# Block of four gated branches, memory cross-attention and a feed-forward network

A Trainium2 kernel in raw Bass, and a series of changes to it. Each change is traced through the code, then its result is given.

The kernel keeps activations in SBUF with features on partitions and all 1088 tokens along the free dimension. SP streams weight slabs, Pool takes part in splitting them into high and low parts, and PE forms each product from three split terms in one of two PSUM sets. ACT and DVE drain these sets, with ACT computing sigmoids, squares, roots and high parts, and DVE the sums, reciprocals and low parts. In each of the two phases of `residual_tiles` DVE accumulates the squares of the eight residual tiles in `tmp[0]`, and PE sums them over partitions with a matmul against ones. Explicit semaphores order the engines: `ready` and `drained` count the PSUM sets by parity, while counters such as `gated` and `sumsq` guard the shared tiles `tmp[0]` to `tmp[2]`.

## The inputs

The reference program's inputs, by name, type and shape:

~~~text
x_prompt: float32 [1, 1024, 1024]
x_sample: float32 [8, 8, 1024]
state_pool: float32 [1, 8, 15, 512]
state_sconv: float32 [1, 8, 2, 512]
state_cconv: float32 [1, 8, 30, 512]
cache_mem_k: float32 [1, 8, 256, 4, 256]
cache_mem_v: float32 [1, 8, 256, 4, 256]
mem_prompt: float32 [1, 256, 1024]
norm_mix_g: float32 [1, 1024]
w_in: float32 [1, 1024, 8192]
pool_w: float32 [1, 4, 128, 128]
pool_scale: float32 [1, 512]
sconv_w: float32 [1, 3, 512]
sgu_ln_g: float32 [1, 512]
sgu_ln_b: float32 [1, 512]
sgu_w: float32 [1, 4, 128, 128]
sgu_b: float32 [1, 4, 128]
cconv_w: float32 [1, 31, 512]
cconv_b: float32 [1, 512]
cconv_ln_g: float32 [1, 512]
cconv_ln_b: float32 [1, 512]
w_branch: float32 [1, 4, 512, 1024]
b_gate: float32 [1, 4, 1024]
w_mix_out: float32 [1, 1024, 1024]
norm_x_g: float32 [1, 1024]
norm_mem_g: float32 [1, 1024]
w_xq: float32 [1, 1024, 1024]
w_xk: float32 [1, 1024, 1024]
w_xv: float32 [1, 1024, 1024]
w_xo: float32 [1, 1024, 1024]
norm_ffn_g: float32 [1, 1024]
w_ff1: float32 [1, 1024, 4096]
w_ff2: float32 [1, 4096, 1024]
norm_f_g: float32 [1024]
~~~

## The kernel

This version passes the check below. Parts that the changes do not touch are left out, as marked.

~~~python
from contextlib import ExitStack
import numpy as np
import concourse.bass as bass
from concourse import mybir
F32 = mybir.dt.float32
F32R = mybir.dt.float32r
ALU = mybir.AluOpType
ACT = mybir.ActivationFunctionType
AX_X = mybir.AxisListType.X
P = 128
D_MODEL = 1024
SEQ = 1024
DEC_B, DEC_L = 8, 8
N_SAMPLE = DEC_B * DEC_L
T = SEQ + N_SAMPLE
W_BR = 512
KT = D_MODEL // P
CT = W_BR // P
N_MEM = 256
MT = N_MEM // P
HEADS = 4
HEAD_DIM = D_MODEL // HEADS
D_FF = 4 * D_MODEL
EPS = 1e-6
POOL_H, SCONV_H, CCONV_H = 15, 2, 30
SCONV_K, CCONV_K = 3, 31
TOK_TILES = [(i * P, min(P, T - i * P)) for i in range(9)]
CW = 364
CHUNKS = [(0, CW), (CW, CW), (2 * CW, T - 2 * CW)]
TAIL = SEQ - 2 * CW
VA_CCW, VA_SCW, VA_PSC, VA_CCB, VA_LNG, VA_LNB, VA_N = 0, 31, 34, 35, 36, 37, 38
VB_MIX, VB_X, VB_FFN, VB_MEM, VB_GATE, VB_N = 0, 2, 4, 6, 8, 16
TILE = T * 4
REGION = KT * TILE
EXT_D = CCONV_H + SEQ + DEC_B * (CCONV_H + DEC_L)
EXT_A = POOL_H + SEQ + DEC_B * (POOL_H + DEC_L)
EXT_B = SCONV_H + SEQ + DEC_B * (SCONV_H + DEC_L)
IN_A, IN_BH, IN_BB, IN_BC, IN_CU, IN_CV, IN_DA, IN_DB, IN_G = 0, 4, 8, 12, 16, 20, 24, 28, 32
BRANCHES = [2, 0, 1, 3]
S_CV = 0
S_D = S_CV + 4
S_CU = S_D + 16
S_A = S_CU + 12
S_B = S_A + 4
S_GATE = S_B + 12
S_MIX = S_GATE + 48
S_Q = S_MIX + 8
S_XO = S_Q + 8
S_FF = S_XO + 8
S_END = S_FF + 64
N_P0 = 0
N_CV = 11
N_D = N_CV + 4
N_CU = N_D + 8
N_A = N_CU + 8
N_B = N_A + 8
N_GATE = N_B + 14
N_MIX = N_GATE + 64
N_Q = N_MIX + 8
N_XO = N_Q + 9
N_FF = N_XO + 8
N_END = N_FF + 65
AUX_ORDER = (["vec", "ws", "pl", "cc", "x0", "x1", "x2", "x3", "v0a", "v0b", "x4", "x5", "v1a", "v1b",
              "x6", "x7", "v2a", "v2b", "x8", "v3a", "v3b", "K0", "K1", "tail_d", "V0", "V1", "tail_a", "tail_b"]
             + [f"y{m}{h}" for m in range(KT) for h in "ab"])
AUX = {name: n for n, name in enumerate(AUX_ORDER)}
RING_XT, RING_C, RING_A, RING_B, RING_D = 0, 9, 13, 17, 21
RING_OF = {2: RING_C, 0: RING_A, 1: RING_B, 3: RING_D}
TAPS_D, TAPS_CU, TAPS_A, TAPS_B = [4, 12, 12, 12], 8, 4, [18, 18, 0, 0]
assert sum(TAPS_D) + 4 * TAPS_CU + 4 * TAPS_A + sum(TAPS_B) == CT * CCONV_K
class Chain:
    def __init__(self, eng, sem):
        self.eng, self.sem, self.n, self.i, self.per = eng, sem, 0, None, 0
    def link(self, ins):
        self.n += 1
        ins.then_inc(self.sem, 1)
        self.eng.wait_ge(self.sem, self.n if self.i is None else self.i * self.per + self.n)
    def enter(self, i, per):
        self.i, self.per, self.start = i, per, self.n
    def leave(self, count):
        assert self.n - self.start == self.per, (self.n - self.start, self.per)
        self.i = None
        self.n = self.start + self.per * count
def build(nc, a, o, scratch):
    ctx = ExitStack()
    with ctx:
        _build(nc, a, o, scratch, ctx)
def _build(nc, a, o, scratch, ctx):
    base = nc.sbuf_base + (-nc.sbuf_base) % 32
    def at(name, shape, offset, dt=F32):
        return nc.alloc_sbuf_tensor_at(name, shape, dt, offset=base + offset)
    def S(name):
        return ctx.enter_context(nc.semaphore(name))
    Q = [REGION * i for i in range(5)]
# ... lines 95 to 179 left out
    PS = ctx.enter_context(nc.psum_tensor("PS", [P, 8, 512], F32))
    def pset(n):
        return PS[:, 3 * (n % 2):3 * (n % 2) + 3, :]
    def flat(ap):
        return ap.rearrange("p a b -> p (a b)")
    def spans(ap):
        return [ap[:, 0:2 * CW].rearrange("p (c n) -> p c n", c=2), ap[:, 2 * CW:T]]
    def pspans(n):
        s = pset(n)
        return [s[:, 0:2, 0:CW], s[:, 2, 0:T - 2 * CW]]
    def pieces(ap):
        return [ap[:, 0:2 * CW].rearrange("p (c n) -> p c n", c=2), ap[:, 2 * CW:SEQ],
                ap[:, SEQ:T].rearrange("p (b l) -> p b l", b=DEC_B)]
    def ppieces(n):
        s = pset(n)
        return [s[:, 0:2, 0:CW], s[:, 2, 0:TAIL],
                s[:, 2, TAIL:TAIL + N_SAMPLE].rearrange("p (b l) -> p b l", b=DEC_B)]
    def epieces(ext, head):
        return [ext[:, head:head + 2 * CW].rearrange("p (c n) -> p c n", c=2), ext[:, head + 2 * CW:head + SEQ],
                eseq(ext, head, head)]
    def eseq(ext, head, first):
        s = ext[:, head + SEQ:head + SEQ + DEC_B * (head + DEC_L)].rearrange("p (b l) -> p b l", b=DEC_B)
        return s[:, :, first:first + DEC_L]
    def eheads(ext, head):
        s = ext[:, head + SEQ:head + SEQ + DEC_B * (head + DEC_L)].rearrange("p (b l) -> p b l", b=DEC_B)
        return s[:, :, 0:head]
    def vb(row, kt):
        return vec_b[:, 4 * row + kt:4 * row + kt + 1]
    def vbd(row, kt):
        return vec_b[:, bass.ds(kt + 4 * row, 1)]
    def va(row, ct):
        return vec_a[:, 4 * row + ct:4 * row + ct + 1]
# ... lines 212 to 215 left out
    w_hi_done, w_split, w_begun = S("w_hi_done"), S("w_split"), S("w_begun")
    act_step, dve_step, pool_step = S("act_step"), S("dve_step"), S("pool_step")
    ident_ready, ones_ready, zeros_ready = S("ident_ready"), S("ones_ready"), S("zeros_ready")
    x_in = [S(f"x_in{i}") for i in range(4)]
# ... lines 220 to 233 left out
    stage_in, br_hi_done, br_lo_done = S("stage_in"), S("br_hi_done"), S("br_lo_done")
    gated, mv_hi_done, mv_lo_done = S("gated"), S("mv_hi_done"), S("mv_lo_done")
    xres_in = [S(f"xres_in{i}") for i in range(4)]
    scaled, xs_hi_done, xs_lo_done, res_sq, sumsq = (
        S("scaled"), S("xs_hi_done"), S("xs_lo_done"), S("res_sq"), S("sumsq"))
    r_var, r_std, r_ready = S("r_var"), S("r_std"), S("r_ready")
    kv_in = [S(f"kv_in{i}") for i in range(4)]
# ... lines 241 to 263 left out
    def x_rows(t):
        if t < 8:
            return x_prompt[P * t:P * t + P, :]
        return x_sample if t == 8 else mem[P * (t - 9):P * (t - 8), :]
    def x_height(t):
        return N_SAMPLE if t == 8 else P
    def hsplit(t):
        if t < 9:
            t0, tw = TOK_TILES[t]
            return h_hi[:, :, t0:t0 + tw], h_lo[:, :, t0:t0 + tw]
        m0 = (t - 9) * P
        return mem_hi[:, :, m0:m0 + P], mem_lo[:, :, m0:m0 + P]
    def stage_of(q):
        return vring[:, 1, :] if q == 0 else tmp[0][:, :]
    SETUP = 16 * 17
    block = ctx.enter_context(nc.Block())
    @block.sync
    def _(sp):
        def slab(z, src, i=None, per=0, kts=KT):
            zz = z if i is None else i * per + z
            if i is not None or z >= 2:
                sp.wait_ge(w_split, zz - 1)
            dst = w_raw[:, z % 2, :].rearrange("p (k n) -> p k n", k=kts)
            sp.dma_start(dst, src).then_inc(w_in_dram[z % 2], 16)
        def load_x(n, t):
            if n >= 4:
                m = n - 4
                if m < 11:
                    sp.wait_ge(xn_ready, m + 1)
                else:
                    sp.wait_ge(aux_ready, AUX[f"x{m - 11}"] + 1)
            sp.dma_start(xring[0:x_height(t), n % 4, :], x_rows(t)).then_inc(x_in[n % 4], 16)
# ... lines 296 to 331 left out
        for q, k in enumerate(BRANCHES):
# ... lines 333 to 335 left out
            else:
                with sp.Fori(0, 2) as i:
                    gate_slabs(q, k, i)
        def square(z0, w, m0, m1):
            with sp.Fori(0, (m1 - m0) // 2) as i:
                for j in range(2):
                    col = sp.snap(i * 2 * P + (m0 + j) * P)
                    slab(z0 + m0 + j, w[:, :, bass.ds(col, P)], i, 2)
        square(S_MIX, w_sq["w_mix_out"], 0, 2)
        n = N_GATE + 62
# ... lines 346 to 351 left out
        def kv_load(n):
            if n < 2:
                src = kv_dram[n]
            else:
                name = "cache_mem_k" if n < 10 else "cache_mem_v"
                src = a[name][0, (n - 2) % 8].rearrange("m h d -> m (h d)")
            sp.dma_start(kvring[:, n % 4, :].rearrange("p (m d) -> p m d", m=MT),
                         src.rearrange("(m p) d -> p m d", p=P)).then_inc(kv_in[n % 4], 16)
        n = N_Q + 8
        sp.wait_ge(ready[n % 2], n // 2 + 1)
        sp.wait_ge(kv_stored, 8 * 16)
# ... lines 363 to 376 left out
        for c in range(4):
            square(S_FF + 16 * c, w_sq["w_ff1"][:, :, c * D_MODEL:(c + 1) * D_MODEL], 0, 8)
            square(S_FF + 16 * c + 8, w_ff2[c], 0, 8)
        n = N_FF + 16 * 3 + 8
        sp.wait_ge(ready[n % 2], n // 2 + 1)
        sp.dma_start(gf[:, :], a["norm_f_g"].unsqueeze(0).broadcast_to([P, D_MODEL])).then_inc(gf_in, 16)
# ... lines 383 to 389 left out
    def _(pool):
        chain = Chain(pool, pool_step)
        pool.wait_ge(ones_ready, 1)
        chain.link(nc.gpsimd.memset(ident[:, :], 0.0))
        nc.gpsimd.affine_select(out=ident[:, :], in_=ident[:, :], compare_op=ALU.not_equal, fill=1.0, base=0,
                                pattern=[[-1, P]], channel_multiplier=1).then_inc(ident_ready, 1)
        chain.link(nc.gpsimd.memset(bd_raw[:, :, :], 0.0))
        pool.wait_ge(pool_step, 2)
        for b in range(DEC_B):
# ... lines 399 to 430 left out
    def _(pe):
        tr = nc.tensor.transpose
        mmul = nc.tensor.matmul
        def take(n, i=None, per=0):
            if i is None:
                if n >= 2:
                    pe.wait_ge(drained[n % 2], n // 2)
            else:
                pe.wait_ge(drained[n % 2], i * (per // 2) + n // 2)
        def take_aux(name):
            if AUX[name] > 0:
                pe.wait_ge(aux_drained, AUX[name])
        def terms(slot, ofs, r_hi, r_lo):
            wh, wl = w_hi[:, slot, ofs:ofs + P], w_lo[:, slot, ofs:ofs + P]
            return ((wh, r_hi), (wh, r_lo), (wl, r_hi))
        def product(n, z, r_hi, r_lo, i=None, per_n=0, per_z=0, kts=KT, ofs=None, wait_slab=True, arrive=None):
            take(n, i, per_n)
            if wait_slab:
                pe.wait_ge(w_split, z + 1 if i is None else i * per_z + z + 1)
            acc = pset(n)
            first = wait_slab
            for kt in range(kts):
                if arrive is not None:
                    pe.wait_ge(arrive[0], arrive[1] + kt + 1)
                o0 = kt * P if ofs is None else ofs(kt)
                for e, (w, r) in enumerate(terms(z % 2, o0, r_hi, r_lo)):
                    for c, (c0, cw) in enumerate(CHUNKS):
                        mm = mmul(acc[:, c, 0:cw], w, r[:, kt, c0:c0 + cw],
                                  start=(kt == 0 and e == 0), stop=(kt == kts - 1 and e == 2))
                        if first:
                            mm.then_inc(w_begun, 1)
                            first = False
            mm.then_inc(ready[n % 2], 1)
        def ones_sum(n, tiles, wait):
            take(n)
            pe.wait_ge(*wait)
            for c, (c0, cw) in enumerate(CHUNKS):
                for j, tl in enumerate(tiles):
                    mm = mmul(pset(n)[:, c, 0:cw], ones[:, 0:1].broadcast_to([P, P]), tl[:, c0:c0 + cw],
                              start=(j == 0), stop=(j == len(tiles) - 1))
            mm.then_inc(ready[n % 2], 1)
# ... lines 472 to 497 left out
        def v_transposed(g):
            take_aux(f"v{g}a")
            pe.wait_ge(drained[(N_CV + g) % 2], (N_CV + g) // 2 + 1)
            for t in range(8):
                mm = tr(flat(PS[:, 6:8, :])[:, t * P:(t + 1) * P], vring[:, g % 2, t * P:(t + 1) * P], ident[:, :])
            mm.then_inc(aux_ready, 1)
            take_aux(f"v{g}b")
            tr(PS[0:N_SAMPLE, 6, 0:P], vring[:, g % 2, SEQ:T], ident[:, :]).then_inc(aux_ready, 1)
        def tails(name, head, count):
            take_aux(name)
            pe.wait_ge(tails_ready, count)
            for ct in range(CT):
                tr(PS[0:N_SAMPLE, 6, ct * P:(ct + 1) * P], tailbuf[:, ct, CCONV_H:], ident[:, :])
                mm = tr(PS[0:head, 7, ct * P:(ct + 1) * P], tailbuf[:, ct, 0:head], ident[:, :])
            mm.then_inc(aux_ready, 1)
# ... lines 513 to 575 left out
        for g in range(CT):
            product(N_A + 2 * g, S_A + g, h_hi, h_lo)
            n = N_A + 2 * g + 1
            take(n)
            pe.wait_ge(pool_in_ready, g + 1)
            for c, (c0, cw) in enumerate(CHUNKS):
                mm = mmul(pset(n)[:, c, 0:cw], pool_wt[:, g, :], pooled[:, c0:c0 + cw], start=True, stop=True)
            mm.then_inc(ready[n % 2], 1)
        tails("tail_a", POOL_H, 2 * CT)
        n = N_B
        for ct in range(CT):
            for j in range(3):
                product(n, S_B + 3 * ct + j, h_hi, h_lo)
                n += 1
            if ct == 1:
                ones_sum(n, [slots_d[:, c, 0:T] for c in range(CT)], (conv_done, CT))
                n += 1
            if ct == 2:
                ones_sum(n, [tmp[2]], (dn_acc, CT - 1))
                n += 1
        tails("tail_b", SCONV_H, 3 * CT)
        for q in range(4):
            bh, bl = br_hi[q % 2], br_lo[q % 2]
            with pe.Fori(0, 2) as i:
                pe.wait_ge(br_lo_done, 4 * q + 4)
                for pair in range(2):
                    z = S_GATE + 12 * q + 3 * pair
                    n = N_GATE + 16 * q + 4 * pair
                    for j in range(2):
                        product(n + j, z + j, h_hi, h_lo, i, 8, 6)
                    for j in range(2):
                        product(n + 2 + j, z + 2, bh, bl, i, 8, 6, kts=CT,
                                ofs=lambda kt, j=j: (2 * kt + j) * P, wait_slab=(j == 0))
        def products(n0, z0, m0, m1, r_hi, r_lo):
            with pe.Fori(0, (m1 - m0) // 2) as i:
                for j in range(2):
                    product(n0 + m0 + j, z0 + m0 + j, r_hi, r_lo, i, 2, 2)
        product(N_MIX, S_MIX, mv_hi, mv_lo, arrive=(mv_lo_done, 0))
        product(N_MIX + 1, S_MIX + 1, mv_hi, mv_lo)
        products(N_MIX, S_MIX, 2, 8, mv_hi, mv_lo)
        product(N_Q, S_Q, xs_hi, xs_lo, arrive=(xs_lo_done, 0))
        ones_sum(N_Q + 1, [tmp[0]], (sumsq, KT + 1))
        product(N_Q + 2, S_Q + 1, xs_hi, xs_lo)
        products(N_Q + 1, S_Q, 2, 8, xs_hi, xs_lo)
        for st in range(2):
            n = N_Q + 8 - (N_Q + 8 - st) % 2
            pe.wait_ge(drained[st], n // 2 + 1)
        pe.wait_ge(kv_in[0], 16)
        for g in range(4):
            if g >= 2:
                pe.wait_ge(at_kl, g - 1)
            for kk in range(2):
                for mt in range(MT):
                    kt = 2 * g + kk
                    mm = tr(PS[:, 4 + g % 2, (2 * kk + mt) * P:(2 * kk + mt + 1) * P],
                            kvring[:, 0, mt * D_MODEL + kt * P:mt * D_MODEL + (kt + 1) * P], ident[:, :])
            mm.then_inc(at_t, 1)
        pe.wait_ge(at_kl, 4)
        pe.wait_ge(mv_lo_done, 2 * KT)
        def score(u):
            h, tk = u // 8, u % 8
            if u >= 4:
                pe.wait_ge(e_ready, u - 3)
            for dt in range(2):
                d = 2 * h + dt
                for e, (q_, k_) in enumerate(((mv_hi, kt_hi), (mv_lo, kt_hi), (mv_hi, kt_lo))):
                    mm = mmul(PS[:, u % 4, 0:N_MEM], q_[:, d, tk * P:(tk + 1) * P], k_[:, d, :],
                              start=(dt == 0 and e == 0), stop=(dt == 1 and e == 2))
            mm.then_inc(sc_ready, 1)
        for u in range(3):
            score(u)
        for u in range(32):
            if u + 3 < 32:
                score(u + 3)
            pe.wait_ge(p_ready, u + 1)
            if u >= 2:
                pe.wait_ge(pt_lo_done, u - 1)
            for mt in range(MT):
                mm = tr(PS[:, 4 + u % 2, mt * P:(mt + 1) * P], probs[:, u % 4, mt * P:(mt + 1) * P], ident[:, :])
            mm.then_inc(pt_ready, 1)
            if u % 4 == 3:
                G, h = u // 4, u // 8
                pe.wait_ge(pt_lo_done, u + 1)
# ... lines 659 to 684 left out
                pe.wait_ge(ks_d, b)
            for kt in range(KT):
                for mt in range(MT):
                    mm = tr(PS[:, kt // 2, (2 * (kt % 2) + mt) * P:(2 * (kt % 2) + mt + 1) * P],
                            kvring[:, n % 4, mt * D_MODEL + kt * P:mt * D_MODEL + (kt + 1) * P], ident[:, :])
            mm.then_inc(ks_t, 1)
            if b == 0:
                pe.wait_ge(o_lo, 16)
                pe.wait_ge(pt_lo_done, 32)
            else:
                sample_scores(b - 1)
        sample_scores(DEC_B - 1)
        pe.wait_ge(sm_p, 1)
        for j in range(2 * HEADS):
            mm = tr(PS[:, 0, j * N_SAMPLE:(j + 1) * N_SAMPLE], p_s[:, j * P:(j + 1) * P],
                    ident[0:N_SAMPLE, 0:N_SAMPLE])
        mm.then_inc(sm_t, 1)
        for b in range(DEC_B):
            n = 10 + b
            pe.wait_ge(kv_in[n % 4], 16 * (n // 4 + 1))
            if b == 0:
                pe.wait_ge(sm_pt, 1)
            for h in range(HEADS):
                for mt in range(MT):
                    j = 2 * h + mt
                    v0 = mt * D_MODEL + h * HEAD_DIM
                    mm = mmul(PS[0:N_SAMPLE, 4 + h, 0:HEAD_DIM], ptm[:, b, j * N_SAMPLE:(j + 1) * N_SAMPLE],
                              kvring[:, n % 4, v0:v0 + HEAD_DIM], start=(b == 0 and mt == 0),
                              stop=(b == 7 and mt == 1))
            mm.then_inc(so_ready, 1)
        pe.wait_ge(so_copied, 1)
        for kt in range(KT):
            mm = tr(PS[:, 1, kt * N_SAMPLE:(kt + 1) * N_SAMPLE], p_s[:, kt * P:(kt + 1) * P],
                    ident[0:N_SAMPLE, 0:N_SAMPLE])
        mm.then_inc(so_t, 1)
        pe.wait_ge(so_lo, 1)
        products(N_XO, S_XO, 0, 8, mv_hi, mv_lo)
        for c in range(4):
            n1, n2, z = N_FF + 16 * c + 1, N_FF + 16 * c + 9, S_FF + 16 * c
            if c == 0:
                product(N_FF, z, xs_hi, xs_lo, arrive=(xs_lo_done, KT))
                ones_sum(N_FF + 1, [tmp[0]], (sumsq, 2 * KT + 2))
                product(n1 + 1, z + 1, xs_hi, xs_lo)
                products(n1, z, 2, 8, xs_hi, xs_lo)
            else:
                products(n1, z, 0, 8, xs_hi, xs_lo)
            product(n2, z + 8, mv_hi, mv_lo, arrive=(hid_ready, KT * c))
            product(n2 + 1, z + 9, mv_hi, mv_lo)
            if c < 3:
                products(n2, z + 8, 2, 8, mv_hi, mv_lo)
        def y_transposed(m):
            n = N_FF + 16 * 3 + 9 + m
            take_aux(f"y{m}a")
            pe.wait_ge(drained[n % 2], n // 2 + 1)
            for t in range(8):
                mm = tr(flat(PS[:, 6:8, :])[:, t * P:(t + 1) * P], x_res[:, m, t * P:(t + 1) * P], ident[:, :])
            mm.then_inc(aux_ready, 1)
            take_aux(f"y{m}b")
            tr(PS[0:N_SAMPLE, 6, 0:P], x_res[:, m, SEQ:T], ident[:, :]).then_inc(aux_ready, 1)
        for m in range(KT):
            if m >= 2:
                product(N_FF + 57 + m, S_FF + 56 + m, mv_hi, mv_lo)
            if m >= 1:
                y_transposed(m - 1)
        y_transposed(KT - 1)
    @block.scalar
    def _(act):
        chain = Chain(act, act_step)
        def copy(out, in_, **kw):
            return nc.scalar.activation(out, in_, ACT.Copy, **kw)
        def wait_ready(n, i=None, per=0):
            act.wait_ge(ready[n % 2], n // 2 + 1 if i is None else i * (per // 2) + n // 2 + 1)
        def drain(n, out, func=ACT.Copy, **kw):
            wait_ready(n)
            for s, d in zip(pspans(n), spans(out)):
                ins = nc.scalar.activation(d, s, func, **kw)
            ins.then_inc(drained[n % 2], 1)
        def load(dst, src, sem):
            act.dma_start(dst, src, allow_slow_non_contiguous=True).then_inc(sem, 16)
        def ring_free(k):
            if k >= 2:
                act.wait_ge(outs[k % 2], 16 * (k // 2))
        for name, row in (("cconv_w", VA_CCW), ("sconv_w", VA_SCW)):
# ... lines 768 to 786 left out
        def token_hi(t):
            n = N_P0 + t
            act.wait_ge(drained[n % 2], n // 2 + 1)
            if t >= 1:
                act.wait_ge(hlo_done, t)
            hi, lo = hsplit(t)
            copy(hi, fbuf[:, t % 2, 0:KT * x_height(t)].rearrange("p (k n) -> p k n", k=KT)).then_inc(hhi_done, 1)
# ... lines 794 to 825 left out
        def x_out(t):
            act.wait_ge(aux_ready, AUX[f"x{t}"] + 1)
            ring_free(t)
            t0, tw = TOK_TILES[t]
            copy(oring[:, t % 2, 0:KT * tw], flat(PS[:, 6:8, :])[:, 0:KT * tw]).then_inc(aux_drained, 1)
            act.wait_ge(aux_drained, AUX[f"x{t}"] + 1)
            act.dma_start(xt_dram[:, :, t0:t0 + tw].rearrange("k p t -> p k t"),
                          oring[:, t % 2, 0:KT * tw].rearrange("p (k t) -> p k t", k=KT)).then_inc(outs[t % 2], 16)
        def v_rows(g):
            act.wait_ge(aux_ready, AUX[f"v{g}a"] + 1)
            copy(v_tok[:, 0:8, g * P:(g + 1) * P],
                 flat(PS[:, 6:8, :]).rearrange("p (t c) -> p t c", t=8)).then_inc(aux_drained, 1)
            act.wait_ge(aux_ready, AUX[f"v{g}b"] + 1)
            copy(v_tok[0:N_SAMPLE, 8, g * P:(g + 1) * P], PS[0:N_SAMPLE, 6, 0:P]).then_inc(aux_drained, 1)
        def store_ring(k, dst, ready_sem, count):
            act.wait_ge(ready_sem, count)
            act.dma_start(dst, oring[:, k % 2, :]).then_inc(outs[k % 2], 16)
# ... lines 843 to 936 left out
        for ct in range(CT):
            if ct >= 1:
                act.wait_ge(drained[(n - 2) % 2], (n - 2) // 2 + 1)
            drain(n, b_h[:, :])
            if ct == 0:
                store_rows("tail_a", tail_a, POOL_H, DEC_L, o["new_pool_prompt"], o["new_pool_sample"])
            stage_load(ct)
            stage_hi(ct)
            n += 3
            if ct >= 1:
                store_ring(RING_B + ct - 1, br_dram[1, ct - 1], ring_full, ct)
            if ct == 1:
                n += 1
                act.wait_ge(dn_mean, 1)
                for c in range(CT):
                    if c >= 2:
                        act.wait_ge(dn_acc, c - 1)
                    nc.scalar.activation(tmp[2 if c == 0 else 0][:, :], slots_d[:, c, 0:T],
                                         ACT.Square).then_inc(dn_sq, 1)
            if ct == 2:
                n += 1
                act.wait_ge(dn_var, 1)
                nc.scalar.activation(tmp[2][:, :], tmp[2][:, :], ACT.Sqrt).then_inc(dn_std, 1)
        store_ring(RING_B + 3, br_dram[1, 3], ring_full, CT)
        for ct in range(CT):
            k = RING_D + ct
            act.wait_ge(dn_y, ct + 1)
            ring_free(k)
            nc.scalar.activation(oring[:, k % 2, :], slots_d[:, ct, 0:T], ACT.Silu, bias=va(VA_LNB, ct),
                                 scale=va(VA_LNG, ct)).then_inc(dn_out, 1)
            store_ring(k, br_dram[3, ct], dn_out, ct + 1)
        store_rows("tail_b", tail_b, SCONV_H, SCONV_H, o["new_sconv_prompt"], o["new_sconv_sample"])
        act.wait_ge(state_out, 16 * (2 + 9 + 1 + 9 + 9))
        for j in range(2):
            act.wait_ge(outs[j], 16 * len(range(j, 25, 2)))
        for q, k in enumerate(BRANCHES):
            with act.Fori(0, 2) as i:
                for mm_ in range(4):
                    pair, j = mm_ // 2, mm_ % 2
                    n = N_GATE + 16 * q + 4 * pair + j
                    m0 = 8 * q + mm_
                    act.wait_ge(gated, i * 4 + (m0 if m0 else 1))
                    wait_ready(n, i, 8)
                    g_t = tmp[1 + j]
                    for s, d in zip(pspans(n), spans(g_t)):
                        ins = nc.scalar.activation(d, s, ACT.Sigmoid,
                                                   bias=vec_b[:, bass.ds(i * 4 + (4 * VB_GATE + 8 * k + mm_), 1)])
                    ins.then_inc(drained[n % 2], 1)
                    if q < 3:
                        u = 4 * (q + 1) + mm_ // 2
                        if j == 0:
                            stage_load(u, i)
                        else:
                            stage_hi(u, i)
                    if q == 3 and j == 1:
                        for jj in range(2):
                            mj = mm_ - 1 + jj
                            act.wait_ge(gated, i * 4 + (8 * q + mj + 2))
                            copy(flat(mv_hi[:, bass.ds(i * 4 + mj, 1), :]),
                                 flat(merged[:, bass.ds(i * 4 + mj, 1), :])).then_inc(mv_hi_done, 1)
        def residual_tiles(ph, n0):
            with act.Fori(0, 4) as i:
                for j in range(2):
                    n = n0 + j
                    act.wait_ge(drained[n % 2], i + (n // 2 + 1))
                    act.wait_ge(sumsq, i * 2 + (9 * ph + 1 + j))
                    nc.scalar.activation(tmp[2][:, :], flat(x_res[:, bass.ds(i * 2 + j, 1), :]),
                                         ACT.Square).then_inc(res_sq, 1)
                    act.wait_ge(scaled, i * 2 + (8 * ph + j + 1))
                    copy(flat(xs_hi[:, bass.ds(i * 2 + j, 1), :]), tmp[1][:, :]).then_inc(xs_hi_done, 1)
        def root(ph):
            act.wait_ge(r_var, ph + 1)
            nc.scalar.activation(tmp[0][:, :], tmp[0][:, :], ACT.Sqrt).then_inc(r_std, 1)
        residual_tiles(0, N_MIX)
        root(0)
        def query_hi(m, n, i=None):
            act.wait_ge(drained[n % 2], n // 2 + 1 if i is None else i + (n // 2 + 1))
            dst = mv_hi[:, m, :] if i is None else flat(mv_hi[:, bass.ds(i * 2 + m, 1), :])
            copy(dst, tmp[1 + m % 2][:, :]).then_inc(mv_hi_done, 1)
        query_hi(0, N_Q)
        query_hi(1, N_Q + 2)
        with act.Fori(0, 3) as i:
            for j in range(2):
                query_hi(2 + j, N_Q + 3 + j, i)
        for g in range(4):
            act.wait_ge(at_t, g + 1)
            copy(flat(kt_hi[:, 2 * g:2 * g + 2, :]), PS[:, 4 + g % 2, :]).then_inc(at_kh, 1)
        act.wait_ge(kv_in[1], 16)
        copy(flat(v_hi[:, :, :]), kvring[:, 1, :]).then_inc(at_vh, 1)
        scale = HEAD_DIM ** -0.5
        for v in range(32 + 3):
            if v < 32:
                act.wait_ge(mx_ready, v + 1)
                if v >= 4:
                    act.wait_ge(pt_ready, v - 3)
                nc.scalar.activation(probs[:, v % 4, :], PS[:, v % 4, 0:N_MEM], ACT.Exp,
                                     bias=sm[:, 4 + v % 4:5 + v % 4], scale=scale,
                                     accum_out=sm[:, 8 + v % 4:9 + v % 4]).then_inc(e_ready, 1)
            if 1 <= v <= 32:
                u = v - 1
                act.wait_ge(rs_ready, u + 1)
                copy(probs[:, u % 4, :], probs[:, u % 4, :], scale=sm[:, 12 + u % 4:13 + u % 4]).then_inc(p_ready, 1)
            if v >= 3 and (v - 3) % 4 == 3:
                G = (v - 3) // 4
                h, t0 = G // 2, 512 * (G % 2)
                for dt in range(2):
                    act.wait_ge(pv_ready, 2 * G + dt + 1)
                    copy(mv_hi[:, 2 * h + dt, t0:t0 + 512], PS[:, 6 + dt, :]).then_inc(o_hi, 1)
            if 2 <= v <= 33:
                u = v - 2
                act.wait_ge(pt_ready, u + 1)
                c0 = (u % 4) * P
                copy(pt_hi[:, :, c0:c0 + P],
                     PS[:, 4 + u % 2, 0:2 * P].rearrange("p (m t) -> p m t", m=2)).then_inc(pt_hi_done, 1)
        for b in range(DEC_B):
# ... lines 1052 to 1066 left out
        def hidden(m, n, count, i=None):
            act.wait_ge(drained[n % 2], n // 2 + 1 if i is None else i + (n // 2 + 1))
            act.wait_ge(hid_ready, count if i is None else i * 2 + count)
            nc.scalar.activation(tmp[2][:, :], tmp[1][:, :], ACT.Square).then_inc(relu_done, 1)
            act.wait_ge(relu_done, count + 1 if i is None else i * 2 + (count + 1))
            dst = mv_hi[:, m, :] if i is None else flat(mv_hi[:, bass.ds(i * 2 + m, 1), :])
            copy(dst, tmp[2][:, :]).then_inc(hid_hi, 1)
        for c in range(4):
            n1 = N_FF + 16 * c + 1
            m0 = 0
            if c == 0:
                hidden(0, N_FF, 0)
                hidden(1, n1 + 1, 1)
                m0 = 2
            with act.Fori(0, (8 - m0) // 2) as i:
                for j in range(2):
                    hidden(m0 + j, n1 + m0 + j, 8 * c + m0 + j, i)
        for m in range(KT):
            act.wait_ge(aux_ready, AUX[f"y{m}a"] + 1)
# ... lines 1086 to 1098 left out
    def _(dve):
        chain = Chain(dve, dve_step)
        link = chain.link
        v = nc.vector
        taps = [0]
        def wait_ready(n, i=None, per=0):
            dve.wait_ge(ready[n % 2], n // 2 + 1 if i is None else i * (per // 2) + n // 2 + 1)
# ... lines 1106 to 1162 left out
        def keep_tails(ext, head, ct):
            v.tensor_copy(tailbuf[:, ct, 0:head], ext[:, SEQ:SEQ + head])
            v.tensor_copy(tailbuf[:, ct, CCONV_H:].rearrange("p (b l) -> p b l", b=DEC_B),
                          eseq(ext, head, head)).then_inc(tails_ready, 1)
# ... lines 1167 to 1259 left out
        for ct in range(CT):
# ... lines 1261 to 1278 left out
                        ins = v.scalar_tensor_tensor(out=dst, in0=src, scalar=w, in1=dst, op0=ALU.mult, op1=ALU.add)
                link(ins)
            k = RING_B + ct
            dve.wait_ge(outs[k % 2], 16 * (k // 2))
            wait_ready(nb_)
            for s, x_, d in zip(pspans(nb_), spans(acc), spans(oring[:, k % 2, :])):
                ins = v.tensor_tensor(d, s, x_, ALU.mult)
            ins.then_inc(drained[nb_ % 2], 1)
            dve.wait_ge(drained[nb_ % 2], nb_ // 2 + 1)
            dve.sem_inc(ring_full, 1)
            stage_lo(ct)
            conv_taps(TAPS_B[ct])
            if ct == 1:
                wait_ready(n)
                for c in range(CT):
                    for s, d in zip(pspans(n), spans(slots_d[:, c, 0:T])):
                        ins = v.scalar_tensor_tensor(out=d, in0=s, scalar=-1.0 / W_BR, in1=d, op0=ALU.mult,
                                                     op1=ALU.add)
                ins.then_inc(drained[n % 2], 1)
                dve.wait_ge(drained[n % 2], n // 2 + 1)
                dve.sem_inc(dn_mean, 1)
                n += 1
                for c in range(1, CT):
                    dve.wait_ge(dn_sq, c + 1)
                    v.tensor_tensor(tmp[2][:, :], tmp[2][:, :], tmp[0][:, :], ALU.add).then_inc(dn_acc, 1)
                    dve.wait_ge(dn_acc, c)
            if ct == 2:
                wait_ready(n)
                for s, d in zip(pspans(n), spans(tmp[2])):
                    ins = v.tensor_scalar(d, s, 1.0 / W_BR, EPS, ALU.mult, ALU.add)
                ins.then_inc(drained[n % 2], 1)
                dve.wait_ge(drained[n % 2], n // 2 + 1)
                dve.sem_inc(dn_var, 1)
                n += 1
                dve.wait_ge(dn_std, 1)
                link(v.reciprocal(tmp[2][:, :], tmp[2][:, :]))
                for c in range(CT):
                    v.tensor_tensor(slots_d[:, c, 0:T], slots_d[:, c, 0:T], tmp[2][:, :], ALU.mult).then_inc(dn_y, 1)
        assert taps[0] == CT * CCONV_K
        for j in range(2):
            dve.wait_ge(outs[j], 16 * len(range(j, 25, 2)))
        dve.sem_inc(gated, 1)
        for q in range(4):
            with dve.Fori(0, 2) as i:
                for mm_ in range(4):
                    pair, j = mm_ // 2, mm_ % 2
                    ng = N_GATE + 16 * q + 4 * pair + j
                    n = ng + 2
                    g_t = tmp[1 + j]
                    wait_ready(n, i, 8)
                    dve.wait_ge(drained[ng % 2], i * 4 + (ng // 2 + 1))
                    for s, d in zip(pspans(n), spans(g_t)):
                        ins = v.tensor_tensor(d, s, d, ALU.mult)
                    ins.then_inc(drained[n % 2], 1)
                    dve.wait_ge(drained[n % 2], i * 4 + (n // 2 + 1))
                    m_t = flat(merged[:, bass.ds(i * 4 + mm_, 1), :])
                    if q == 0:
                        v.tensor_copy(m_t, g_t[:, :]).then_inc(gated, 1)
                    else:
                        v.tensor_tensor(m_t, m_t, g_t[:, :], ALU.add).then_inc(gated, 1)
                    if q < 3 and j == 1:
                        stage_lo(4 * (q + 1) + mm_ // 2, i)
                    if q == 3:
                        dve.wait_ge(mv_hi_done, i * 4 + (mm_ + 1))
                        v.tensor_tensor(flat(mv_lo[:, bass.ds(i * 4 + mm_, 1), :]), m_t,
                                        flat(mv_hi[:, bass.ds(i * 4 + mm_, 1), :]).bitcast(F32),
                                        ALU.subtract).then_inc(mv_lo_done, 1)
        def residual_tiles(ph, n0, row):
            c0 = 9 * ph + 1
            v.memset(tmp[0][:, :], 0.0).then_inc(sumsq, 1)
            dve.wait_ge(sumsq, c0)
            with dve.Fori(0, 4) as i:
                for j in range(2):
                    n = n0 + j
                    dve.wait_ge(ready[n % 2], i + (n // 2 + 1))
                    x_t = x_res[:, bass.ds(i * 2 + j, 1), :]
                    x_f = flat(x_t)
                    for s, d in zip(pspans(n), spans(x_f)):
                        ins = v.tensor_tensor(d, s, d, ALU.add)
                    ins.then_inc(drained[n % 2], 1)
                    dve.wait_ge(drained[n % 2], i + (n // 2 + 1))
                    v.tensor_scalar(tmp[1][:, :], x_f, vec_b[:, bass.ds(i * 2 + (4 * row + j), 1)], None,
                                    ALU.mult).then_inc(scaled, 1)
                    dve.wait_ge(res_sq, i * 2 + (8 * ph + j + 1))
                    v.tensor_tensor(tmp[0][:, :], tmp[0][:, :], tmp[2][:, :], ALU.add).then_inc(sumsq, 1)
                    dve.wait_ge(sumsq, i * 2 + (c0 + j + 1))
                    dve.wait_ge(scaled, i * 2 + (8 * ph + j + 1))
                    dve.wait_ge(xs_hi_done, i * 2 + (8 * ph + j + 1))
                    v.tensor_tensor(flat(xs_lo[:, bass.ds(i * 2 + j, 1), :]), tmp[1][:, :],
                                    flat(xs_hi[:, bass.ds(i * 2 + j, 1), :]).bitcast(F32),
                                    ALU.subtract).then_inc(xs_lo_done, 1)
        def inverse_rms(ph, n):
            wait_ready(n)
            for s, d in zip(pspans(n), spans(tmp[0])):
                ins = v.tensor_scalar(d, s, 1.0 / D_MODEL, EPS, ALU.mult, ALU.add)
            ins.then_inc(drained[n % 2], 1)
            dve.wait_ge(drained[n % 2], n // 2 + 1)
            dve.sem_inc(r_var, 1)
            dve.wait_ge(r_std, ph + 1)
            v.reciprocal(tmp[0][:, :], tmp[0][:, :]).then_inc(r_ready, 1)
            dve.wait_ge(r_ready, ph + 1)
        for i in range(4):
            dve.wait_ge(xres_in[i], 16)
        residual_tiles(0, N_MIX, VB_X)
        inverse_rms(0, N_Q + 1)
        def query(m, n, count, i=None):
            cnt = n // 2 + 1 if i is None else i + (n // 2 + 1)
            dve.wait_ge(ready[n % 2], cnt)
            t_ = tmp[1 + m % 2]
            for s, r, d in zip(pspans(n), spans(tmp[0]), spans(t_)):
                ins = v.tensor_tensor(d, s, r, ALU.mult)
            ins.then_inc(drained[n % 2], 1)
            dve.wait_ge(drained[n % 2], cnt)
            dve.wait_ge(mv_hi_done, count + 1 if i is None else i * 2 + (count + 1))
            hi = mv_hi[:, m, :] if i is None else flat(mv_hi[:, bass.ds(i * 2 + m, 1), :])
            lo = mv_lo[:, m, :] if i is None else flat(mv_lo[:, bass.ds(i * 2 + m, 1), :])
            v.tensor_tensor(lo, t_[:, :], hi.bitcast(F32), ALU.subtract).then_inc(mv_lo_done, 1)
        query(0, N_Q, KT)
        query(1, N_Q + 2, KT + 1)
        with dve.Fori(0, 3) as i:
            for j in range(2):
                query(2 + j, N_Q + 3 + j, KT + 2 + j, i)
        for g in range(4):
            dve.wait_ge(at_kh, g + 1)
            v.tensor_tensor(flat(kt_lo[:, 2 * g:2 * g + 2, :]), PS[:, 4 + g % 2, :],
                            flat(kt_hi[:, 2 * g:2 * g + 2, :]).bitcast(F32), ALU.subtract).then_inc(at_kl, 1)
        dve.wait_ge(at_vh, 1)
# ... lines 1406 to 1408 left out
        for w_ in range(32 + 3):
# ... lines 1410 to 1418 left out
            if w_ >= 3 and (w_ - 3) % 4 == 3:
                G = (w_ - 3) // 4
# ... lines 1421 to 1425 left out
            if 2 <= w_ <= 33:
                u = w_ - 2
                dve.wait_ge(pt_hi_done, u + 1)
                c0 = (u % 4) * P
                v.tensor_tensor(pt_lo[:, :, c0:c0 + P], PS[:, 4 + u % 2, 0:2 * P].rearrange("p (m t) -> p m t", m=2),
                                pt_hi[:, :, c0:c0 + P].bitcast(F32), ALU.subtract).then_inc(pt_lo_done, 1)
        dve.wait_ge(pv_ready, 16)
        for r in range(4):
# ... lines 1434 to 1474 left out
        residual_tiles(1, N_XO, VB_FFN)
        inverse_rms(1, N_FF + 1)
        def hidden(m, n, count, i=None):
            cnt = n // 2 + 1 if i is None else i + (n // 2 + 1)
# ... lines 1479 to 1486 left out
        for c in range(4):
            n1, n2 = N_FF + 16 * c + 1, N_FF + 16 * c + 9
            m0 = 0
            if c == 0:
                hidden(0, N_FF, 0)
                hidden(1, n1 + 1, 1)
                m0 = 2
            with dve.Fori(0, (8 - m0) // 2) as i:
                for j in range(2):
                    hidden(m0 + j, n1 + m0 + j, 8 * c + m0 + j, i)
            with dve.Fori(0, 4) as i:
                for j in range(2):
# ... lines 1499 to 1515 left out
_INS = ["x_prompt", "x_sample", "state_pool", "state_sconv", "state_cconv", "cache_mem_k", "cache_mem_v",
# ... lines 1517 to 1519 left out
_OUTS = {
# ... lines 1521 to 1532 left out
def kernel(**inputs):
# ... lines 1534 to 1538 left out
    for name in _INS:
        x = _np.ascontiguousarray(inputs[name])
        arrays[f"in_{name}"] = x
        a[name] = nc.dram_tensor(f"in_{name}", x.shape, mybir.dt.from_np(x.dtype), kind="ExternalInput").ap()
    for name, shape in _OUTS.items():
        o[name] = nc.dram_tensor(f"out_{name}", shape, F32, kind="ExternalOutput").ap()
    scratch = {
        "xt": nc.dram_tensor("xt_scratch", (KT, P, T), F32).ap(),
        "branch": nc.dram_tensor("branch_scratch", (4, CT, P, T), F32).ap(),
        "kv": nc.dram_tensor("kv_scratch", (2, N_MEM, D_MODEL), F32).ap(),
# ... lines 1549 to 1553 left out
~~~

## The check

Each version is built for the chip and then run in the instruction-level simulator with its race detector on. The run must end, and the outputs must be finite and agree with the reference within bounds. A version can fail by a data race (a PSUM bank conflict among them), a semaphore race, a deadlock, NaN or inf, wrong values, a read of memory that it has not written, or a refusal by the build. The simulator fills memory that was never written with NaN and refuses most reads of bytes that still belong to an earlier tile.

## Change 1, to the kernel above

~~~diff
--- before.py
+++ after.py
@@ -1344,9 +1344,9 @@
                                         flat(mv_hi[:, bass.ds(i * 4 + mm_, 1), :]).bitcast(F32),
                                         ALU.subtract).then_inc(mv_lo_done, 1)
         def residual_tiles(ph, n0, row):
-            c0 = 9 * ph + 1
-            v.memset(tmp[0][:, :], 0.0).then_inc(sumsq, 1)
-            dve.wait_ge(sumsq, c0)
+            v.memset(tmp[0][:, :], 0.0).then_inc(dve_step, 1)
+            chain.n += 1
+            dve.wait_ge(dve_step, chain.n)
             with dve.Fori(0, 4) as i:
                 for j in range(2):
                     n = n0 + j
@@ -1361,7 +1361,7 @@
                                     ALU.mult).then_inc(scaled, 1)
                     dve.wait_ge(res_sq, i * 2 + (8 * ph + j + 1))
                     v.tensor_tensor(tmp[0][:, :], tmp[0][:, :], tmp[2][:, :], ALU.add).then_inc(sumsq, 1)
-                    dve.wait_ge(sumsq, i * 2 + (c0 + j + 1))
+                    dve.wait_ge(sumsq, i * 2 + (8 * ph + j + 1))
                     dve.wait_ge(scaled, i * 2 + (8 * ph + j + 1))
                     dve.wait_ge(xs_hi_done, i * 2 + (8 * ph + j + 1))
                     v.tensor_tensor(flat(xs_lo[:, bass.ds(i * 2 + j, 1), :]), tmp[1][:, :],
~~~

The DVE memset of `tmp[0]` in `residual_tiles` now signals and is awaited on `dve_step`, and the DVE wait after each sum into `tmp[0]` counts `sumsq` from `8 * ph`. Two things are to be checked: whether the count that `chain.n` gives is the one `dve_step` reaches by that memset, and whether the `sumsq` counts awaited by ACT and PE are reached by the increments left.

`Chain.link` raises `n` by one with each increment of `dve_step`, and `leave` sets `n` to `self.start + self.per * count`, so outside a loop `chain.n` is the number of increments. The memset adds one to both, so `dve.wait_ge(dve_step, chain.n)` is met when the memset completes. This place holds.

`sumsq` is now raised only by the adds into `tmp[0]`, eight in a phase. For the first tile of phase 0 DVE drains product 117 into `x_res`, scales it into `tmp[1]`, and waits for `res_sq` at 1 before its first add. Only ACT's square raises `res_sq`, and it stands behind `act.wait_ge(sumsq, i * 2 + (9 * ph + 1 + j))`, which is 1. `sumsq` is 0, and the add that would raise it is the one DVE holds back. The circle is closed.

PE's waits for `KT + 1` = 9 and `2 * KT + 2` = 18 are also out of reach, but the first tile stops the kernel before PE comes to them.

Verdict: it deadlocks.

Result: the version deadlocked.

~~~text
DeadlockException: Deadlock detected!
simulate(): machine quiescent with 7 timeline(s) still parked — deadlock:
  Core 0: DVE waits for ACT, ACT waits for DVE.
  The program has branches, so an instruction said to be still to come may never run.
  Core 0: DVE is stuck at I-12775 (TensorTensor, kernel.py:1363): res_sq (Sem168) is 0 and must be >= 1. ACT I-10835 (Activation, kernel.py:1003) would add 1, but comes 1 instruction after I-13927, where ACT is stuck; 3 more instructions would add to it.
  Core 0: ACT is stuck at I-13927 (FusedRegOps, just before kernel.py:1003): sumsq (Sem169) is 0 and must be >= 1. DVE I-12775 (TensorTensor, kernel.py:1363) would add 1, but DVE is stuck at it; 3 more instructions would add to it.
[cut]
~~~

## Change 2, to the kernel above

~~~diff
--- before.py
+++ after.py
@@ -723,7 +723,7 @@
             n1, n2, z = N_FF + 16 * c + 1, N_FF + 16 * c + 9, S_FF + 16 * c
             if c == 0:
                 product(N_FF, z, xs_hi, xs_lo, arrive=(xs_lo_done, KT))
-                ones_sum(N_FF + 1, [tmp[0]], (sumsq, 2 * KT + 2))
+                ones_sum(N_FF + 1, [tmp[0]], (sumsq, 2 * KT))
                 product(n1 + 1, z + 1, xs_hi, xs_lo)
                 products(n1, z, 2, 8, xs_hi, xs_lo)
             else:
@@ -999,7 +999,7 @@
                 for j in range(2):
                     n = n0 + j
                     act.wait_ge(drained[n % 2], i + (n // 2 + 1))
-                    act.wait_ge(sumsq, i * 2 + (9 * ph + 1 + j))
+                    act.wait_ge(sumsq, i * 2 + (8 * ph + j))
                     nc.scalar.activation(tmp[2][:, :], flat(x_res[:, bass.ds(i * 2 + j, 1), :]),
                                          ACT.Square).then_inc(res_sq, 1)
                     act.wait_ge(scaled, i * 2 + (8 * ph + j + 1))
~~~

PE's second `ones_sum` on `tmp[0]` now waits for `sumsq` at `2 * KT`, and ACT's wait before squaring into `tmp[2]` becomes `8 * ph + j` per tile. Two things are to be checked: whether every DVE add into `tmp[0]` has finished before `ones_sum(N_FF + 1, ...)` reads it, and whether DVE has finished reading `tmp[2]` for the preceding tile before ACT overwrites it.

The memset still raises `sumsq`, so phase 1 runs from 10 for the memset to 18 for the eighth add, and a count of 16 alone leaves two adds open. Ahead of that `ones_sum`, PE runs `product(N_FF, z, xs_hi, xs_lo, arrive=(xs_lo_done, KT))`, which at `kt` = 7 waits for `xs_lo_done` at 16. DVE's sixteenth subtract stands behind `dve.wait_ge(sumsq, i * 2 + (c0 + j + 1))`, here 6 + 12 = 18. The Trainium skill's TensorE page states that matmuls start in program order, so the ones matmuls read a complete `tmp[0]`.

Before squaring tile m = 2i + j, ACT also waits on `drained` for product `n0` + m. DVE raises that count with its add into `x_res` for tile m, issued after its own wait for `sumsq` at `c0` + m. That is the memset, or the add of tile m - 1 that read `tmp[2]`. It is also the very count ACT used to ask for, so the overwrite still follows the read.

Verdict: it passes the check.

Result: the version passed the check.

## Change 3, to the kernel above

~~~diff
--- before.py
+++ after.py
@@ -1361,7 +1361,7 @@
                                     ALU.mult).then_inc(scaled, 1)
                     dve.wait_ge(res_sq, i * 2 + (8 * ph + j + 1))
                     v.tensor_tensor(tmp[0][:, :], tmp[0][:, :], tmp[2][:, :], ALU.add).then_inc(sumsq, 1)
-                    dve.wait_ge(sumsq, i * 2 + (c0 + j + 1))
+                    dve.wait_ge(sumsq, i * 2 + (8 * ph + j + 1))
                     dve.wait_ge(scaled, i * 2 + (8 * ph + j + 1))
                     dve.wait_ge(xs_hi_done, i * 2 + (8 * ph + j + 1))
                     v.tensor_tensor(flat(xs_lo[:, bass.ds(i * 2 + j, 1), :]), tmp[1][:, :],
~~~

In the DVE's `residual_tiles`, the `sumsq` wait after each add into `tmp[0]` now asks for `8 * ph + j + 1` per tile instead of `c0 + j + 1`. Two things are to be checked: whether each add into `tmp[0]` has completed before the next tile's add reads it, and whether the last add has completed before `inverse_rms` overwrites `tmp[0]`.

In phase 0 the memset brings `sumsq` to 1 and the add of tile m to m + 2, while DVE's new wait asks for m + 1. It is met before that add completes, so it no longer orders the add. The add of tile m + 1, however, waits for `res_sq` at 8ph + m + 2, raised by ACT's square of that tile. ACT issues this square after `act.wait_ge(sumsq, i * 2 + (9 * ph + 1 + j))`, which for tile m + 1 is 9ph + m + 2: the memsets, the earlier phase's adds and this phase's adds through tile m. So each add reads a finished `tmp[0]`, by way of ACT.

`inverse_rms` writes `tmp[0]` only after `wait_ready(n)`. The count it needs comes from the last matmul of `ones_sum`, and PE issues those matmuls after `sumsq` reaches `KT + 1` = 9 in phase 0 and `2 * KT + 2` = 18 in phase 1. These are the counts of the eighth add, so that add is complete and summed before DVE overwrites the tile.

Verdict: it passes the check.

Result: the version passed the check.

## Change 4, on top of change 2

~~~diff
--- before.py
+++ after.py
@@ -614,7 +614,7 @@
         product(N_MIX + 1, S_MIX + 1, mv_hi, mv_lo)
         products(N_MIX, S_MIX, 2, 8, mv_hi, mv_lo)
         product(N_Q, S_Q, xs_hi, xs_lo, arrive=(xs_lo_done, 0))
-        ones_sum(N_Q + 1, [tmp[0]], (sumsq, KT + 1))
+        ones_sum(N_Q + 1, [tmp[0]], (sumsq, KT))
         product(N_Q + 2, S_Q + 1, xs_hi, xs_lo)
         products(N_Q + 1, S_Q, 2, 8, xs_hi, xs_lo)
         for st in range(2):
@@ -975,7 +975,7 @@
                     pair, j = mm_ // 2, mm_ % 2
                     n = N_GATE + 16 * q + 4 * pair + j
                     m0 = 8 * q + mm_
-                    act.wait_ge(gated, i * 4 + (m0 if m0 else 1))
+                    act.wait_ge(gated, i * 4 + (m0 - 1 if m0 else 0))
                     wait_ready(n, i, 8)
                     g_t = tmp[1 + j]
                     for s, d in zip(pspans(n), spans(g_t)):
@@ -991,7 +991,7 @@
                     if q == 3 and j == 1:
                         for jj in range(2):
                             mj = mm_ - 1 + jj
-                            act.wait_ge(gated, i * 4 + (8 * q + mj + 2))
+                            act.wait_ge(gated, i * 4 + (8 * q + mj + 1))
                             copy(flat(mv_hi[:, bass.ds(i * 4 + mj, 1), :]),
                                  flat(merged[:, bass.ds(i * 4 + mj, 1), :])).then_inc(mv_hi_done, 1)
         def residual_tiles(ph, n0):
@@ -1317,7 +1317,6 @@
         assert taps[0] == CT * CCONV_K
         for j in range(2):
             dve.wait_ge(outs[j], 16 * len(range(j, 25, 2)))
-        dve.sem_inc(gated, 1)
         for q in range(4):
             with dve.Fori(0, 2) as i:
                 for mm_ in range(4):
@@ -1344,9 +1343,9 @@
                                         flat(mv_hi[:, bass.ds(i * 4 + mm_, 1), :]).bitcast(F32),
                                         ALU.subtract).then_inc(mv_lo_done, 1)
         def residual_tiles(ph, n0, row):
-            c0 = 9 * ph + 1
-            v.memset(tmp[0][:, :], 0.0).then_inc(sumsq, 1)
-            dve.wait_ge(sumsq, c0)
+            v.memset(tmp[0][:, :], 0.0).then_inc(dve_step, 1)
+            chain.n += 1
+            dve.wait_ge(dve_step, chain.n)
             with dve.Fori(0, 4) as i:
                 for j in range(2):
                     n = n0 + j
@@ -1361,7 +1360,7 @@
                                     ALU.mult).then_inc(scaled, 1)
                     dve.wait_ge(res_sq, i * 2 + (8 * ph + j + 1))
                     v.tensor_tensor(tmp[0][:, :], tmp[0][:, :], tmp[2][:, :], ALU.add).then_inc(sumsq, 1)
-                    dve.wait_ge(sumsq, i * 2 + (c0 + j + 1))
+                    dve.wait_ge(sumsq, i * 2 + (8 * ph + j + 1))
                     dve.wait_ge(scaled, i * 2 + (8 * ph + j + 1))
                     dve.wait_ge(xs_hi_done, i * 2 + (8 * ph + j + 1))
                     v.tensor_tensor(flat(xs_lo[:, bass.ds(i * 2 + j, 1), :]), tmp[1][:, :],
~~~

The DVE's opening increment of `gated` and the memset's increment of `sumsq` are removed, the memset uses `dve_step`, and the waits on both semaphores are renumbered. Two things are to be checked: whether all earlier DVE use of `tmp[1]` and `tmp[2]` is over before ACT's first sigmoids write them, and whether each renumbered `sumsq` wait in both phases is reachable and covers the adds it guards.

The four DVE multiplies that read `tmp[2]` each raise `dn_y`, and ACT passes `act.wait_ge(dn_y, ct + 1)` with `ct` = 3. The last branch product, which reads `acc`, is covered by `store_ring(RING_B + 3, br_dram[1, 3], ring_full, CT)`, because DVE raises `ring_full` after waiting on that product's `drained`. Behind it come only `stage_lo`, whose `stage_of` names `vring` or `tmp[0]`, and `conv_taps` with 0 taps. Both ACT waits precede the gate loop, so the first two sigmoids need no `gated` count. Gate k = 8q + 4i + `mm_` later waits for at least k - 1, so gate k - 2 has left its tile. The copies of `merged` end at 4 + 24 + 3 + 1 = 32, all accumulations.

`sumsq` now counts adds only, eight in a phase. For tile m ACT waits for 8ph + m, the adds before it, and DVE for 8ph + m + 1, its own. PE asks for 8, then 16. The memset completes before the first add, since `chain.n` rises with its `dve_step` increment.

Verdict: it passes the check.

Result: the version passed the check.

## Change 5, to the kernel above

~~~diff
--- before.py
+++ after.py
@@ -999,7 +999,7 @@
                 for j in range(2):
                     n = n0 + j
                     act.wait_ge(drained[n % 2], i + (n // 2 + 1))
-                    act.wait_ge(sumsq, i * 2 + (9 * ph + 1 + j))
+                    act.wait_ge(sumsq, i * 2 + (8 * ph + j))
                     nc.scalar.activation(tmp[2][:, :], flat(x_res[:, bass.ds(i * 2 + j, 1), :]),
                                          ACT.Square).then_inc(res_sq, 1)
                     act.wait_ge(scaled, i * 2 + (8 * ph + j + 1))
~~~

ACT's wait in `residual_tiles` before squaring `x_res` into `tmp[2]` now asks `sumsq` for `8 * ph + j` per tile instead of `9 * ph + 1 + j`. Two things are to be checked: whether the wait on `drained` places ACT's write of `tmp[2]` after DVE's add that reads the preceding square, and whether earlier users of `tmp[2]` have finished before each phase's first square.

ACT's new count for tile m = 2i + j is 8ph + m, while `sumsq` stands at 9ph + 1 + m once the memset and the adds through tile m - 1 are complete. The count alone could pass early. The line above it waits on `drained` for product `n0` + m: with `n0` = 117 tile 0 needs `drained[1]` at 59, and tile 1 needs `drained[0]` at 60. DVE raises these with its add into `x_res` for the same tile. In DVE's order that add follows `dve.wait_ge(sumsq, i * 2 + (c0 + j + 1))` of tile m - 1, so the add that read the preceding square is complete.

Before phase 0, ACT's last copy of `merged` waited for `gated` at 4 + 24 + 3 + 2 = 33, the opening increment and all 32 reads of the gate tiles. Before phase 1, the drain of tile 0 stands behind `dve.wait_ge(sumsq, c0)` with `c0` = 10, the count ACT formerly awaited itself. Every order the old wait gave therefore still reaches ACT through `drained`.

Verdict: it passes the check.

Result: the version passed the check.

## Change 6, on top of change 4

~~~diff
--- before.py
+++ after.py
@@ -614,7 +614,7 @@
         product(N_MIX + 1, S_MIX + 1, mv_hi, mv_lo)
         products(N_MIX, S_MIX, 2, 8, mv_hi, mv_lo)
         product(N_Q, S_Q, xs_hi, xs_lo, arrive=(xs_lo_done, 0))
-        ones_sum(N_Q + 1, [tmp[0]], (sumsq, KT))
+        ones_sum(N_Q + 1, [tmp[0]], (sumsq, KT + 1))
         product(N_Q + 2, S_Q + 1, xs_hi, xs_lo)
         products(N_Q + 1, S_Q, 2, 8, xs_hi, xs_lo)
         for st in range(2):
~~~

PE's wait before `ones_sum(N_Q + 1, [tmp[0]], ...)` now asks `sumsq` for `KT + 1` instead of `KT`. Two things are to be checked: whether `tmp[0]` holds the squares of all `KT` tiles when that `ones_sum` reads it, and whether DVE can bring `sumsq` to `KT + 1` without first needing a result that PE produces after this wait.

In the version it starts from, the memset raises `dve_step`, and only the adds into `tmp[0]` raise `sumsq`, once for each of `KT` = 8 tiles. At 8 the squares of all tiles are in `tmp[0]`, so a wait for 8 already covers them. The contents are not at fault.

The ninth increment can come only from the first add of `residual_tiles(1, N_XO, VB_FFN)`. In DVE's order `inverse_rms(0, N_Q + 1)` stands ahead of it and opens with `wait_ready(n)` for product 126, which needs `ready[0]` at 126 // 2 + 1 = 64. The even products 0 to 124 have given 63.

The sixty-fourth comes from the last matmul of `ones_sum(N_Q + 1, [tmp[0]], (sumsq, KT + 1))`. PE issues those matmuls only after `pe.wait_ge(*wait)` has seen `sumsq` at 9, and it stays at 8. PE waits for an add that DVE reaches after `inverse_rms`, and DVE waits there for PE's sum, so neither moves again.

Verdict: it deadlocks.

Result: the version deadlocked.

~~~text
DeadlockException: Deadlock detected!
simulate(): machine quiescent with 23 timeline(s) still parked — deadlock:
  Core 0: DVE waits for PE, PE waits for DVE.
  The program has branches, so an instruction said to be still to come may never run.
  Core 0: DVE is stuck at I-12821 (TensorScalarPtr, kernel.py:1372): acc0_ready (Sem100) is 63 and must be >= 64. PE I-6242 (Matmult, kernel
~~~
